# A change to a kernel

A Trainium2 kernel in Tile. Each change is traced through the code before it is run; then its result is given, and at the end why.

## The inputs

From the reference program:

~~~python
D_MODEL = 1024
BATCH = 1
SEQ = 1024
DEPTH = 1
D_MIX = D_MODEL
POOL_WINDOWS = (2, 4, 8, 16)
POOL_GROUPS = len(POOL_WINDOWS)
POOL_CH = 64
POOL_WIDTH = POOL_GROUPS * POOL_CH
MAX_WIN = max(POOL_WINDOWS)
HGRN_WIDTH = D_MIX - POOL_WIDTH
HGRN_HEAD_DIM = 128
HGRN_HEADS = HGRN_WIDTH // HGRN_HEAD_DIM
CHUNK = 64
D_FF = 4 * D_MODEL
RMS_EPS = 1e-5
IN_WIDTH = POOL_WIDTH + 4 * HGRN_WIDTH
kernel_name = "hymba_pool_hgrn2_hybrid"
_drawn_inputs = setup_inputs
def setup_inputs(seed: int = 0) -> dict:
    key = jax.random.key(seed)
    ks = jax.random.split(key, 12)
    f32 = jnp.float32
    x = jax.random.normal(ks[0], (BATCH, SEQ, D_MODEL), f32)
    norm_mix_g = 1.0 + 0.05 * jax.random.normal(ks[1], (DEPTH, D_MODEL), f32)
    w_in = jax.random.normal(ks[2], (DEPTH, D_MODEL, IN_WIDTH), f32) * D_MODEL ** -0.5
    pool_w = jax.random.normal(ks[3], (DEPTH, POOL_GROUPS, POOL_CH, POOL_CH), f32) * POOL_CH ** -0.5
    pool_scale = 1.0 + 0.1 * jax.random.normal(ks[4], (DEPTH, POOL_WIDTH), f32)
    hgrn_lb_logits = 0.5 * jax.random.normal(ks[5], (DEPTH, HGRN_WIDTH), f32)
    hgrn_norm_g = 1.0 + 0.05 * jax.random.normal(ks[6], (DEPTH, HGRN_WIDTH), f32)
    w_out = jax.random.normal(ks[7], (DEPTH, D_MIX, D_MODEL), f32) * D_MIX ** -0.5
    norm_mlp_g = 1.0 + 0.05 * jax.random.normal(ks[8], (DEPTH, D_MODEL), f32)
    w_up = jax.random.normal(ks[9], (DEPTH, D_MODEL, D_FF), f32) * D_MODEL ** -0.5
    w_down = jax.random.normal(ks[10], (DEPTH, D_FF, D_MODEL), f32) * D_FF ** -0.5
    final_norm_g = 1.0 + 0.05 * jax.random.normal(ks[11], (D_MODEL,), f32)
    return {"x": x, "norm_mix_g": norm_mix_g, "w_in": w_in, "pool_w": pool_w,
            "pool_scale": pool_scale, "hgrn_lb_logits": hgrn_lb_logits,
            "hgrn_norm_g": hgrn_norm_g, "w_out": w_out, "norm_mlp_g": norm_mlp_g,
            "w_up": w_up, "w_down": w_down, "final_norm_g": final_norm_g}
def setup_inputs(seed=0):
    import zlib
    import numpy as np
    out = dict(_drawn_inputs(seed))
    spreads = {}
    factors = {}
    for name, (base, spread) in spreads.items():
        noise = np.random.default_rng([zlib.crc32(name.encode()), seed]).standard_normal(out[name].shape)
        drawn = base * np.exp(spread * noise) if base else spread * noise
        out[name] = __import__('jax').numpy.asarray(drawn.astype(out[name].dtype))
    for name, factor in factors.items():
        out[name] = (out[name] * factor).astype(out[name].dtype)
    return out
~~~

## The kernel

This version passes the check below.

~~~python
from contextlib import ExitStack
import numpy as np
import concourse.bass as bass
import concourse.tile as tile
from concourse import mybir
from concourse.masks import make_identity
from concourse._compat import with_exitstack
F32 = mybir.dt.float32
F32R = mybir.dt.float32r
BF16 = mybir.dt.bfloat16
U8 = mybir.dt.uint8
AF = mybir.ActivationFunctionType
ALU = mybir.AluOpType
P = 128
S = 1024
D = 1024
NT = S // P
KT = D // P
POOL_W = 256
HW = 768
NH = 6
D_FF = 4096
EPS = 1e-5
WINDOWS = (2, 4, 8, 16)
PAD = 16
MIXED_AT = 3
LAGS = {"start": 9, "near": (3, 0), "level": 4, "64": 2, "keys": 3, "updates": 2, "output": 4}
WARM_UP = 14
MIX_ORDER = (2, 3, 4, 5, 6, 0, 1, 7)
LEVELS = (1, 2, 4, 8, 16, 32)
FF_GROUP = 4
N_GROUPS = D_FF // (P * FF_GROUP)
def storage_tile(chunk):
    return chunk // 2 + chunk % 2 * (NT // 2)
def storage_rows():
    order = np.empty((NT, P), np.int64)
    for c in range(NT):
        chunk = np.arange(c * P, (c + 1) * P)
        order[storage_tile(c)] = chunk[::-1] if c % 2 else chunk
    return order.reshape(S)
@with_exitstack
def kernel_body(
    ctx: ExitStack,
    tc: tile.TileContext,
    x: bass.AP,
    x_t: bass.AP,
    norm_mix_g: bass.AP,
    w_in: bass.AP,
    pool_w: bass.AP,
    pool_scale: bass.AP,
    hgrn_lb_logits: bass.AP,
    hgrn_norm_g: bass.AP,
    w_out: bass.AP,
    norm_mlp_g: bass.AP,
    w_up: bass.AP,
    w_down: bass.AP,
    final_norm_g: bass.AP,
    masks_in: bass.AP,
    pool_const: bass.AP,
    out: bass.AP,
):
    nc = tc.nc
    pe, act, dve, pool = nc.tensor, nc.scalar, nc.vector, nc.gpsimd
    const = ctx.enter_context(tc.tile_pool(name="const", bufs=1))
    big = ctx.enter_context(tc.tile_pool(name="big", bufs=4))
    psd = ctx.enter_context(tc.tile_pool(name="psd", bufs=3, space=bass.MemoryType.PSUM))
    pss = ctx.enter_context(tc.tile_pool(name="pss", bufs=2, space=bass.MemoryType.PSUM))
    psm = ctx.enter_context(tc.tile_pool(name="psm", bufs=3, space=bass.MemoryType.PSUM))
    def dense_ps(name):
        return psd.tile([P, 512], F32, tag="dense", name=name)
    def score_ps(name):
        return pss.tile([P, 512], F32, tag="score", name=name)
    def misc_ps(name):
        return psm.tile([P, 512], F32, tag="misc", name=name)
    ident = const.tile([P, P], F32, name="ident")
    make_identity(nc, ident)
    dmask = const.tile([P, 32], U8, name="dmask")
    lmask = const.tile([P, len(LEVELS) * 2, NT // 2, 32], U8, name="lmask")
    ones = const.tile([P, 32], F32, name="ones")
    pconst = const.tile([P, 2, PAD + 1], F32, name="pconst")
    nhalf = const.tile([P, NT], F32, name="nhalf")
    pool.memset(nhalf, -0.5)
    junk = const.tile([P, 512], BF16, name="junk")
    g1 = const.tile([P, KT], F32, name="g1")
    pscale = const.tile([P, 2], F32, name="pscale")
    hg = const.tile([P, NH], F32, name="hg")
    lbl = const.tile([P, NH], F32, name="lbl")
    lb = const.tile([P, NH], F32, name="lb")
    om = const.tile([P, NH], F32, name="om")
    pw = const.tile([P, 2, P], F32, name="pw")
    def bcast_row(row, name):
        t = const.tile([P, D], F32, tag="gb", name=name)
        nc.sync.dma_start(t, row.partition_broadcast(P))
        return t
    def split(hi, lo, src):
        act.copy(hi, src)
        dve.tensor_tensor(out=lo, in0=src, in1=hi.bitcast(F32), op=ALU.subtract)
    def mm3(ps, lhs, rhs, start, stop):
        (lh, ll), (rh, rl) = lhs, rhs
        pe.matmul(ps, lh, rh, start=start, stop=False)
        pe.matmul(ps, lh, rl, start=False, stop=False)
        pe.matmul(ps, ll, rh, start=False, stop=stop)
    def rstd_of(ss, n, width, small, name):
        ms = small.tile([P, n], F32, tag="ms", name=f"ms_{name}")
        dve.tensor_scalar(ms, ss, 1.0 / width, EPS, op0=ALU.mult, op1=ALU.add)
        r = small.tile([P, n], F32, tag="rstd", name=f"rstd_{name}")
        pool.tensor_tensor(out=r, in0=ms, in1=nhalf[:, :n], op=ALU.pow)
        return r
    def transposed(src, hi, lo, col, name):
        for b in range(2):
            pt = misc_ps(f"pt_{name}_{b}")
            for j in range(4):
                pe.transpose(pt[:, j * P:(j + 1) * P], src[:, (4 * b + j) * P:(4 * b + j + 1) * P], ident)
            pv = pt.rearrange("p (j t) -> p j t", j=4)
            split(hi[:, 4 * b:4 * b + 4, col:col + P], lo[:, 4 * b:4 * b + 4, col:col + P], pv)
    def big_pair(name):
        return [
            tuple(big.tile([P, KT, 512], F32R, tag="big", name=f"{name}_{part}{h}") for part in ("hi", "lo"))
            for h in range(2)
        ]
    small = ctx.enter_context(tc.tile_pool(name="small", bufs=4))
    wring = {"raw": [], "split": [], "n": 0}
    wring["raw"] += [ctx.enter_context(tc.tile_pool(name="wraw", bufs=2))] * 2
    wring["split"] += [ctx.enter_context(tc.tile_pool(name="wsplit", bufs=4))] * 4
    def load_w(src, shape, name, queue=nc.sync):
        n = wring["n"]
        wring["n"] += 1
        raw = wring["raw"][n % len(wring["raw"])].tile([P, *shape], F32, tag="raw", name=f"raw_{name}")
        queue.dma_start(raw, src)
        pool_ = wring["split"][n % len(wring["split"])]
        hi = pool_.tile([P, *shape], F32R, tag="whi", name=f"whi_{name}")
        lo = pool_.tile([P, *shape], F32R, tag="wlo", name=f"wlo_{name}")
        split(hi, lo, raw)
        return hi, lo
    w_in_v = w_in[0].rearrange("(j p) c -> p j c", p=P)
    w_up_v = w_up[0].rearrange("(j p) c -> p j c", p=P)
    mixp = tc.alloc_tile_pool(name="mixp", bufs=NH, side="right")
    mix = [None] * KT
    with ExitStack() as pa:
        ha = pa.enter_context(tc.tile_pool(name="ha", bufs=2))
        HALF = S // 2
        V0 = POOL_W + 2 * HW
        def strided(t, offset, dims):
            ap = t[:, :] if len(t.shape) == 2 else t.rearrange("p a b -> p (a b)")
            return bass.AP(ap.tensor, ap.offset + offset, [ap.ap[0], *[list(d) for d in dims]])
        def queries(t, m):
            return strided(t, m, [(HALF - m, 2), (2 * m, HALF // (2 * m)), (1, m)])
        def keys(t, m):
            return strided(t, 0, [(HALF + m, 2), (2 * m, HALF // (2 * m)), (1, m)])
        def sibling(t, of_keys, m):
            n = HALF // m
            off, step = (1, n - 1) if of_keys else (0, n + 1)
            return strided(t, off, [(step, 2), (2, n // 2), (0, m)])
        def v_weights(pair):
            c0 = V0 + pair * 256
            return [load_w(w_in_v[:, 4 * b:4 * b + 4, c0:c0 + 256], [4, 256], f"v{pair}_{b}") for b in range(2)]
        warm = small.tile([P, 1], F32, tag="ss", name="warm")
        act.activation(warm, nhalf[:, :1], AF.Square)
        act.dma_start(g1, norm_mix_g)
        dve.memset(junk, 0.0)
        for i in range(WARM_UP):
            pe.matmul(score_ps(f"warm_{i}"), junk[:, :P], junk, start=True, stop=True)
        x_t_v = x_t.rearrange("(j p) t -> p j t", p=P)
        def load_xt(h, b, tag, bufs=2):
            t = ha.tile([P, 2, HALF], F32, tag=tag, name=f"xt_{h}_{b}", bufs=bufs)
            nc.sync.dma_start(t, x_t_v[:, 2 * b:2 * b + 2, h * HALF:(h + 1) * HALF])
            return t
        def load_rows(i):
            t = ha.tile([P, D], F32, tag=("T", "Kn")[i % 2], name=f"xn_{i}", bufs=1)
            nc.sync.dma_start(t, x[0, i * P:(i + 1) * P, :])
            return t
        scores = ha.tile([P, NT, P], F32, name="scores", tag="scores", bufs=1)
        hT = big_pair("hT")
        vts = {}
        pool.memset(pw, 0.0)
        pool.memset(scores, 0.0)
        rms_col = const.tile([P, NT], F32, name="rms_col")
        rms_row = const.tile([P, S], F32, tag="gb", name="rms_row")
        def split_xt(t, h, b):
            for e in range(2):
                j = 2 * b + e
                hi, lo = hT[h][0][:, j, :], hT[h][1][:, j, :]
                act.activation(hi, t[:, e, :], AF.Copy, scale=g1[:, j:j + 1])
                dve.scalar_tensor_tensor(
                    out=lo, in0=t[:, e, :], scalar=g1[:, j:j + 1], in1=hi.bitcast(F32), op0=ALU.mult, op1=ALU.subtract
                )
        def row_scales(h, tiles):
            ss = small.tile([P, 4], F32, tag="sso", name=f"ssx_{h}")
            for i, t in enumerate(tiles):
                squares = ha.tile([P, D], BF16, tag="pair", name=f"squares_{h}_{i}", bufs=3)
                act.activation(squares, t, AF.Square, accum_out=ss[:, i:i + 1])
            ms = small.tile([P, 4], F32, tag="ms", name=f"msx_{h}")
            dve.tensor_scalar(ms, ss, 1.0 / D, EPS, op0=ALU.mult, op1=ALU.add)
            r = rms_col[:, 4 * h:4 * h + 4]
            pool.tensor_tensor(out=r, in0=ms, in1=nhalf[:, :4], op=ALU.pow)
            rb = ha.tile([P, 4, P], F32, tag="pair", name=f"rb_{h}", bufs=3)
            dve.tensor_copy(rb, r[:, :, None].to_broadcast([P, 4, P]))
            pt = misc_ps(f"pt_rms_{h}")
            for i in range(4):
                pe.transpose(pt[:, i * P:(i + 1) * P], rb[:, i, :], ident)
            act.copy(rms_row[:, h * HALF:(h + 1) * HALF], pt)
        def finish(work):
            while True:
                try:
                    next(work)
                except StopIteration as end:
                    return end.value
        def dense_V(pair, ws, i):
            if i == 0:
                for hd in (2 * pair, 2 * pair + 1):
                    vts[hd] = ha.tile([P, NT, P], F32, tag="V", name=f"V_{hd}", bufs=3)
            ps = dense_ps(f"ps_v{pair}_{i}")
            for e in range(2):
                h, c = hT[(i + e) // 4], ((i + e) % 4) * P
                for j in range(KT):
                    w = ws[j // 4]
                    mm3(
                        ps[:, e * 256:(e + 1) * 256],
                        (h[0][:, j, c:c + P], h[1][:, j, c:c + P]),
                        (w[0][:, j % 4, :], w[1][:, j % 4, :]),
                        j == 0, j == KT - 1,
                    )
                    if j % 2:
                        yield
            return ps
        def scaled_V(pair, ps, i):
            for hd in range(2):
                for e in range(2):
                    act.activation(
                        vts[2 * pair + hd][:, i + e, :], ps[:, e * 256 + hd * P:e * 256 + (hd + 1) * P],
                        AF.Copy, scale=rms_col[:, i + e:i + e + 1],
                    )
        def col_tile(c0, name):
            return load_w(w_in_v[:, :, c0:c0 + P], [KT, P], name)
        def dense_T(dst, w, h, name):
            ps = dense_ps(f"ps_{name}_{h}")
            for j in range(KT):
                mm3(ps, (w[0][:, j, :], w[1][:, j, :]), (hT[h][0][:, j, :], hT[h][1][:, j, :]), j == 0, j == KT - 1)
                yield
            rv, pv = rms_row[:, h * HALF:(h + 1) * HALF], ps
            if len(dst.shape) == 3:
                rv, pv = rv.rearrange("p (c t) -> p c t", t=P), pv.rearrange("p (c t) -> p c t", t=P)
            dve.tensor_tensor(out=dst, in0=pv, in1=rv, op=ALU.mult)
            return ps
        def gated(t, w, h, name):
            sl = t[:, h * HALF:(h + 1) * HALF]
            ps = yield from dense_T(sl, w, h, name)
            act.activation(ps, sl, AF.Sigmoid)
            dve.tensor_tensor(out=sl, in0=ps, in1=sl, op=ALU.mult)
        def forget(f, k, w, h, hd):
            f, k = (t[:, h * HALF:(h + 1) * HALF] for t in (f, k))
            yield from dense_T(k, w, h, f"f{hd}")
            act.activation(f, k, AF.Sigmoid)
            act.activation(k, k, AF.Sigmoid, scale=-1.0)
            dve.tensor_scalar(k, k, om[:, hd:hd + 1], None, op0=ALU.mult)
            pool.tensor_scalar(f, f, om[:, hd:hd + 1], lb[:, hd:hd + 1], op0=ALU.mult, op1=ALU.add)
        def head_tiles(hd):
            return [ha.tile([P, S], F32, tag=tag, name=f"{tag}_{hd}") for tag in "QFK"]
        def gate_input(hd):
            return ha.tile([P, S], F32, tag="G", name=f"g_{hd}", bufs=1)
        def q_weights(hd):
            return col_tile(POOL_W + hd * P, f"q_{hd}")
        def f_weights(hd):
            return col_tile(POOL_W + HW + hd * P, f"f{hd}")
        xts, xns, w0 = {}, [], []
        for b, tag in enumerate("QQKK"):
            xts[0, b] = load_xt(0, b, tag)
            split_xt(xts[0, b], 0, b)
            if b < 2:
                c0 = V0
                w0.append(load_w(w_in_v[:, 4 * b:4 * b + 4, c0:c0 + 256], [4, 256], f"v0_{b}"))
        xns = [load_rows(i) for i in range(4)]
        wq = q_weights(0)
        for b, tag in enumerate("FFGS"):
            xts[1, b] = load_xt(1, b, tag, 2 if tag == "F" else 1)
            if b == 1:
                wf = f_weights(0)
            split_xt(xts[1, b], 1, b)
        xns += [load_rows(i) for i in range(4, NT)]
        pool.memset(ones, 1.0)
        mraw = ha.tile([P, len(LEVELS) * 2 + 1, 32], mybir.dt.int32, tag="Kn", name="mraw", bufs=1)
        nc.sync.dma_start(mraw, masks_in)
        nc.sync.dma_start(pconst, pool_const)
        nc.sync.dma_start(pscale, pool_scale)
        nc.sync.dma_start(hg, hgrn_norm_g)
        nc.sync.dma_start(lbl, hgrn_lb_logits)
        for k in range(2):
            for e in range(2):
                nc.sync.dma_start(pw[e * 64:(e + 1) * 64, k, e * 64:(e + 1) * 64], pool_w[0, 2 * k + e])
        for li in range(0, 2 * len(LEVELS), 2):
            act.copy(lmask[:, li:li + 2], mraw[:, li:li + 2, None, :].to_broadcast([P, 2, NT // 2, 32]))
        act.copy(dmask, mraw[:, 2 * len(LEVELS), :])
        mx = small.tile([P, NH], F32, tag="lbt", name="lb_shift")
        dve.tensor_tensor(out=mx, in0=lbl, in1=lbl, op=ALU.subtract)
        ex = small.tile([P, NH], F32, tag="lbt", name="lb_exp")
        act.activation(ex, mx, AF.Exp)
        rc = small.tile([P, NH], F32, tag="lbt", name="lb_rcp")
        dve.reciprocal(rc, ex)
        sm = small.tile([P, NH], F32, tag="lbt", name="lb_soft")
        dve.tensor_tensor(out=sm, in0=ex, in1=rc, op=ALU.mult)
        dve.tensor_tensor(out=lb, in0=sm, in1=sm, op=ALU.subtract)
        dve.tensor_scalar(om, lb, -1.0, 1.0, op0=ALU.mult, op1=ALU.add)
        q, f, k = head_tiles(0)
        for h in range(2):
            vps = [finish(dense_V(0, w0, i)) for i in (4 * h, 4 * h + 2)]
            row_scales(h, xns[4 * h:4 * h + 4])
            for e, ps in enumerate(vps):
                scaled_V(0, ps, 4 * h + 2 * e)
            finish(gated(q, wq, h, "q_0"))
            finish(forget(f, k, wf, h, 0))
        def column_sums(ps, terms, cols):
            for g in range(4):
                pe.matmul(ps[g * 32:(g + 1) * 32, cols], ones, terms[:, :, g, :], start=True, stop=True)
        def hgrn(hd, q, f, k, vt):
            sc = scores
            d0 = ha.tile([P, S], F32, tag="pair", name=f"d0_{hd}", bufs=3)
            dve.tensor_tensor(out=d0, in0=q, in1=k, op=ALU.mult)
            dve.tensor_tensor(out=q, in0=q, in1=f, op=ALU.mult)
            d1 = ha.tile([P, HALF], F32, tag="pair", name=f"d1_{hd}", bufs=3)
            dve.tensor_tensor(
                out=d1.rearrange("p (a n m) -> p a n m", a=2, m=1), in0=queries(q, 1), in1=keys(k, 1), op=ALU.mult
            )
            dec = ha.tile([P, S], F32, tag="T", name=f"dec_{hd}", bufs=1)
            t_m, off = deepen(q, k, f, dec, 0, 1)
            ps = score_ps(f"sc_{hd}_near")
            yield LAGS["near"][0]
            column_sums(ps, d0.rearrange("p (c g x) -> p c g x", g=4, x=32), slice(0, 256))
            yield LAGS["near"][1]
            column_sums(ps, d1.rearrange("p (c g x) -> p c g x", g=4, x=16), slice(256, 384))
            for g in range(4):
                pr = slice(g * 32, (g + 1) * 32)
                dve.copy_predicated(
                    sc[pr, :, pr], dmask[pr, None, :].to_broadcast([32, NT, 32]),
                    ps[pr, :256].rearrange("p (c x) -> p c x", x=32),
                )
                dve.copy_predicated(
                    strided(sc[pr], 1 + g * 32, [(HALF - 1, 2), (P, NT // 2), (2, 16)]),
                    lmask[pr, 0:2, :, g % 2 * 16:g % 2 * 16 + 16],
                    ps[pr, 256:384].rearrange("p (a c x) -> p a c x", a=2, x=16),
                )
            for li, m in enumerate(LEVELS[1:], 1):
                if m > 2:
                    t_m, off = deepen(q, k, t_m, dec, off, m // 2)
                kq = ha.tile([P, 2, HALF], F32, tag="pair", name=f"kq_{hd}_{m}", bufs=3)
                ks, qs = kq[:, 0, :], kq[:, 1, :].rearrange("p (a j x) -> p a j x", a=2, x=P // 2)
                act.copy(strided(ks, 0, [(m, 2), (2 * m, HALF // (2 * m)), (1, m)]), keys(k, m))
                act.copy(qs.rearrange("p a j (n m) -> p a (j n) m", m=m), queries(q, m))
                yield LAGS["level"]
                ps = score_ps(f"sc_{hd}_{m}")
                for c in range(NT // 2):
                    for g in range(2):
                        pe.matmul(
                            strided(ps[g * 64:(g + 1) * 64], c * 32, [(128, 2), (1, 32)]),
                            ks[:, c * P + g * 64:c * P + (g + 1) * 64], qs[:, :, c, g * 32:(g + 1) * 32],
                            start=True, stop=True,
                        )
                for g in range(2):
                    pr = slice(g * 64, (g + 1) * 64)
                    for a in range(2):
                        dve.copy_predicated(
                            strided(sc[pr], g * 64 + (a * HALF or m), [(P, NT // 2), (2 * m, 32 // m), (1, m)]),
                            lmask[pr, 2 * li + a, :, :].rearrange("p j (n m) -> p j n m", m=m),
                            ps[pr, a * P:(a + 1) * P].rearrange("p (j n m) -> p j n m", j=NT // 2, m=m),
                        )
            t_m, off = deepen(q, k, t_m, dec, off, 32)
            yield LAGS["64"]
            ps = score_ps(f"sc_{hd}_64")
            for i in (0, 4, 1, 5, 2, 6, 3, 7):
                a = i // 4 * 64
                pe.matmul(
                    ps[a:a + 64, i * 64:(i + 1) * 64], k[:, i * P + a:i * P + a + 64],
                    q[:, i * P + 64 - a:i * P + P - a], start=True, stop=True,
                )
            act.copy(sc[:64, :4, 64:], ps[:64, :256].rearrange("p (c t) -> p c t", c=4))
            act.copy(sc[64:, 4:, :64], ps[64:, 256:].rearrange("p (c t) -> p c t", c=4))
            t_m, off = deepen(q, k, t_m, dec, off, 64)
            kn = ha.tile([P, NT, P], F32, tag="Kn", name=f"kn_{hd}", bufs=1)
            st = ha.tile([P, NT, P], F32, tag="S", name=f"st_{hd}", bufs=1)
            yield LAGS["keys"]
            for b in range(2):
                pt = misc_ps(f"ptk_{hd}_{b}")
                for c in range(4 - b):
                    t0 = (4 * b + c) * P
                    pe.transpose(pt[:, c * P:(c + 1) * P], k[:, t0:t0 + P], ident)
                act.copy(kn[:, 4 * b:4 * b + 4 - b, :], pt[:, :(4 - b) * P].rearrange("p (c t) -> p c t", c=4 - b))
            yield LAGS["updates"]
            pus = []
            for b in range(2):
                pu = misc_ps(f"pu_{hd}_{b}")
                for c in range(4 - b):
                    i = 4 * b + c
                    pe.matmul(pu[:, c * P:(c + 1) * P], kn[:, i, :], vt[:, i, :], start=True, stop=True)
                pus.append(pu)
            for c in range(NT - 1):
                i, nxt = storage_tile(c), storage_tile(c + 1)
                u = pus[i // 4][:, (i % 4) * P:(i % 4 + 1) * P]
                if c == 0:
                    dve.tensor_copy(st[:, nxt, :], u)
                else:
                    dve.scalar_tensor_tensor(
                        out=st[:, nxt, :], in0=st[:, i, :], scalar=t_m[:, i:i + 1], in1=u, op0=ALU.mult, op1=ALU.add,
                    )
            yield LAGS["output"]
            on = ha.tile([P, NT, P], F32, tag="Kn", name=f"on_{hd}", bufs=1)
            for b in range(2):
                po = misc_ps(f"po_{hd}_{b}")
                for c in range(4):
                    i = 4 * b + c
                    pe.matmul(po[:, c * P:(c + 1) * P], sc[:, i, :], vt[:, i, :], start=True, stop=i == 0)
                    if i:
                        pe.matmul(po[:, c * P:(c + 1) * P], q[:, i * P:(i + 1) * P], st[:, i, :], start=False, stop=True)
                ss = small.tile([P, 4], F32, tag="sso", name=f"sso_{hd}_{b}")
                for c in range(4):
                    act.activation(junk[:, :P], po[:, c * P:(c + 1) * P], AF.Square, accum_out=ss[:, c:c + 1])
                r = rstd_of(ss, 4, P, small, f"o_{hd}_{b}")
                dve.tensor_tensor(
                    out=on[:, 4 * b:4 * b + 4, :], in0=po.rearrange("p (c t) -> p c t", c=4),
                    in1=r[:, :, None].to_broadcast([P, 4, P]), op=ALU.mult,
                )
            return on
        def deepen(q, k, t_m, dec, off, m):
            n = S // (2 * m)
            dve.tensor_tensor(out=queries(q, m), in0=queries(q, m), in1=sibling(t_m, False, m), op=ALU.mult)
            dve.tensor_tensor(out=keys(k, m), in0=keys(k, m), in1=sibling(t_m, True, m), op=ALU.mult)
            tv = t_m.rearrange("p (n two) -> p n two", two=2)
            nxt = dec[:, off:off + n]
            dve.tensor_tensor(out=nxt, in0=tv[:, :, 0], in1=tv[:, :, 1], op=ALU.mult)
            return nxt, off + n
        def mixed(hd, on, gate):
            t = mixp.tile([P, S], F32, tag="mix", name=f"mix_{2 + hd}")
            for b in range(2):
                pt = misc_ps(f"pto_{hd}_{b}")
                for c in range(4):
                    pe.transpose(pt[:, c * P:(c + 1) * P], on[:, 4 * b + c, :], ident)
                sl = slice(b * 512, (b + 1) * 512)
                dve.scalar_tensor_tensor(
                    out=t[:, sl], in0=pt, scalar=hg[:, hd:hd + 1], in1=gate[:, sl], op0=ALU.mult, op1=ALU.mult
                )
            mix[2 + hd] = t
        def by_chunk(ap, h):
            v = ap.rearrange("p (c two t) -> p c two t", two=2, t=P)[:, :, h, :]
            return v[:, :, ::-1] if h else v
        def pool_input(kt):
            u = ha.tile([P, S], F32, tag="GQ"[kt], name=f"u_{kt}", bufs=1 + kt)
            w = col_tile(kt * P, f"pool{kt}")
            for h in range(2):
                yield from dense_T(by_chunk(u, h), w, h, f"pool{kt}")
            wins = [ha.tile([P, S], F32, tag=tag, name=f"win{tag}_{kt}") for tag in "KF"]
            prev = u
            for lev in range(2 * kt + 2):
                sh = 1 << lev
                w = wins[lev % 2]
                dve.tensor_copy(w[:, :sh], prev[:, :sh])
                dve.tensor_tensor(out=w[:, sh:], in0=prev[:, sh:], in1=prev[:, :S - sh], op=ALU.add)
                prev = w
            for e in range(2):
                pr = slice(e * 64, (e + 1) * 64)
                w = wins[e]
                dve.tensor_tensor(out=w[pr, :PAD], in0=w[pr, :PAD], in1=pconst[pr, kt, :PAD], op=ALU.mult)
                dve.scalar_tensor_tensor(
                    out=u[pr, :], in0=w[pr, :], scalar=pconst[pr, kt, PAD:], in1=u[pr, :],
                    op0=ALU.mult, op1=ALU.subtract,
                )
            return u
        def pool_output(kt, u):
            t = ha.tile([P, S], F32, tag="V", name=f"mix_{kt}", bufs=3)
            for b in range(2):
                ps = misc_ps(f"psp_{kt}_{b}")
                pe.matmul(ps, pw[:, kt, :], u[:, b * 512:(b + 1) * 512], start=True, stop=True)
                for h in range(2):
                    c0 = h * 512 + b * 256
                    dve.tensor_scalar(
                        t[:, c0:c0 + 256].rearrange("p (c t) -> p c t", t=P), by_chunk(ps, h),
                        pscale[:, kt:kt + 1], None, op0=ALU.mult,
                    )
            mix[kt] = t
        def beside(hd):
            if hd + 1 < NH:
                heads[hd + 1] = q, f, k = head_tiles(hd + 1)
                wq = q_weights(hd + 1)
                for h in range(2):
                    yield from gated(q, wq, h, f"q_{hd + 1}")
                wf = f_weights(hd + 1)
                for h in range(2):
                    yield from forget(f, k, wf, h, hd + 1)
                if hd % 2 == 1:
                    pair = (hd + 1) // 2
                    vw = v_weights(pair)
                    for i in range(0, NT, 2):
                        ps = yield from dense_V(pair, vw, i)
                        scaled_V(pair, ps, i)
            else:
                u0 = yield from pool_input(0)
                u1 = yield from pool_input(1)
            gates[hd] = g = gate_input(hd)
            wg = col_tile(POOL_W + 3 * HW + hd * P, f"g_{hd}")
            for h in range(2):
                yield from gated(g, wg, h, f"g_{hd}")
                if hd + 1 == NH:
                    pool_output(h, (u0, u1)[h])
        heads, gates = {0: (q, f, k)}, {}
        with tc.manual_schedule(engines={mybir.EngineType.PE}):
            chain = hgrn(0, *heads[0], vts[0])
            lag = next(chain) + LAGS["start"]
            for hd in range(NH):
                work = beside(hd)
                step = 0
                while lag is not None:
                    for _ in range(lag):
                        next(work, None)
                    if step == MIXED_AT and hd:
                        mixed(hd - 1, on, gates[hd - 1])
                    step += 1
                    try:
                        lag = next(chain)
                    except StopIteration as end:
                        on, lag = end.value, None
                if hd + 1 < NH:
                    chain = hgrn(hd + 1, *heads[hd + 1], vts[hd + 1])
                    lag = next(chain)
                finish(work)
            mixed(NH - 1, on, gates[NH - 1])
        def row_block(src, r0, n, c0, name):
            return load_w(src[r0 * P:(r0 + n) * P, c0:c0 + 512].rearrange("(j p) c -> p j c", p=P), [n, 512], name)
        def out_weights(dh):
            blocks = [None] * (KT // 2)
            for j in MIX_ORDER[:-1:2]:
                blocks[j // 2] = row_block(w_out[0], j // 2 * 2, 2, dh * 512, f"wo_{dh}_{j // 2}")
            return blocks
        ws = out_weights(0)
        mT = big_pair("mT")
        for h in range(2):
            for j in MIX_ORDER:
                split(mT[h][0][:, j, :], mT[h][1][:, j, :], mix[j][:, h * 512:(h + 1) * 512])
    mixp.release()
    with ExitStack() as pb:
        xb = pb.enter_context(tc.tile_pool(name="xb", bufs=8, reuse_waits="tile"))
        wring["raw"].append(pb.enter_context(tc.tile_pool(name="wraw_b", bufs=1, reuse_waits="tile")))
        wring["split"] += [pb.enter_context(tc.tile_pool(name="wsplit_b", bufs=2, reuse_waits="tile"))] * 2
        hb = pb.enter_context(tc.tile_pool(name="hb", bufs=1, side="right", reuse_waits="tile"))
        xs = []
        for i in range(NT):
            t = xb.tile([P, D], F32, tag="x", name=f"x_{i}")
            nc.sync.dma_start(t, x[0, i * P:(i + 1) * P, :])
            xs.append(t)
        g2 = bcast_row(norm_mlp_g, "g2")
        sss = [small.tile([P, 2], F32, tag="ss2", name=f"ss2_{i}", bufs=8) for i in range(NT)]
        def rstd_of_parts(parts, name):
            for n, ss in enumerate(parts):
                t = small.tile([P, 1], F32, tag="part", name=f"ms{n}_{name}", bufs=8)
                if n == 0:
                    dve.tensor_scalar(t, ss, 1.0 / D, EPS, op0=ALU.mult, op1=ALU.add)
                else:
                    dve.scalar_tensor_tensor(out=t, in0=ss, scalar=1.0 / D, in1=ms, op0=ALU.mult, op1=ALU.add)
                ms = t
            r = small.tile([P, 1], F32, tag="rstd", name=f"rstd_{name}")
            pool.tensor_tensor(out=r, in0=ms, in1=nhalf[:, :1], op=ALU.pow)
            return r
        hns = []
        def mlp_input(i):
            transposed(hns[i], *h2T[i // 4], (i % 4) * P, f"h2_{i}")
        h2T = None
        for dh in range(2):
            if dh:
                ws = out_weights(dh)
            cs = slice(dh * 512, (dh + 1) * 512)
            pso = {}
            for i in range(NT):
                ahead = [i] if i > 1 else [0, 1] if i == 0 else []
                for e in ahead:
                    pso[e] = dense_ps(f"ps_o_{dh}_{e}")
                for n, j in enumerate(MIX_ORDER):
                    w = ws[j // 2]
                    for e in ahead:
                        m, c = mT[e // 4], (e % 4) * P
                        mm3(pso[e], (m[0][:, j, c:c + P], m[1][:, j, c:c + P]), (w[0][:, j % 2, :], w[1][:, j % 2, :]), n == 0, n == KT - 1)
                ps = pso[i]
                dve.tensor_tensor(out=xs[i][:, cs], in0=ps, in1=xs[i][:, cs], op=ALU.add)
                act.activation(junk, xs[i][:, cs], AF.Square, accum_out=sss[i][:, dh:dh + 1])
                if dh:
                    r = rstd_of_parts([sss[i][:, e:e + 1] for e in range(2)], f"n2_{i}")
                    hn = hb.tile([P, D], F32, tag="hid", name=f"hn_{i}", bufs=8)
                    dve.scalar_tensor_tensor(out=hn, in0=xs[i], scalar=r, in1=g2, op0=ALU.mult, op1=ALU.mult)
                    hns.append(hn)
                    if i == 4:
                        h2T = big_pair("h2T")
                    for n in {4: (0, 1), 5: (2,), 6: (3,)}.get(i, ()):
                        mlp_input(n)
        gf = bcast_row(final_norm_g[None, :], "gf")
        for g in range(N_GROUPS):
            hid = [
                tuple(hb.tile([P, S], F32R, tag="hid", name=f"hid{part}_{g}_{a}", bufs=8) for part in "hl")
                for a in range(FF_GROUP)
            ]
            wus = [load_w(w_up_v[:, :, (g * FF_GROUP + a) * P:(g * FF_GROUP + a + 1) * P], [KT, P], f"wu_{g}_{a}") for a in range(FF_GROUP)]
            order = [(a, h) for h in range(2) for a in range(FF_GROUP)] if g == 0 else [(a, h) for a in range(FF_GROUP) for h in range(2)]
            for a, h in order:
                ps = dense_ps(f"ps_u_{g}_{a}_{h}")
                w = wus[a]
                for j in range(KT):
                    mm3(ps, (w[0][:, j, :], w[1][:, j, :]), (h2T[h][0][:, j, :], h2T[h][1][:, j, :]), j == 0, j == KT - 1)
                r = hb.tile([P, 512], F32, tag="relu", name=f"relu_{g}_{a}_{h}", bufs=2)
                act.activation(r, ps, AF.Relu)
                sl = slice(h * 512, (h + 1) * 512)
                sq = hb.tile([P, 512], F32, tag="sq", name=f"sq_{g}_{a}_{h}", bufs=2)
                dve.tensor_tensor(out=sq, in0=ps, in1=r, op=ALU.mult)
                split(hid[a][0][:, sl], hid[a][1][:, sl], sq)
                if g == h == 0:
                    for n in ((4,), (5, 6), (7,), ())[a]:
                        mlp_input(n)
            wds = [
                [row_block(w_down[0], g * FF_GROUP + 2 * b, 2, dh * 512, f"wd_{g}_{dh}_{b}") for b in range(2)]
                for dh in range(2)
            ]
            last = g == N_GROUPS - 1
            pieces = [(i, c0, 512) for c0 in (0, 512) for i in range(NT)]
            if last:
                pieces = [(i, c0, n) for i in range(NT) for c0, n in ([(0, 512), (512, 512)] if i + 1 < NT else [(0, 512), (512, 256), (768, 256)])]
            for i, c0, n in pieces:
                cs = slice(c0, c0 + n)
                ps = dense_ps(f"ps_d_{g}_{c0}_{i}")[:, :n]
                c = slice(i * P, (i + 1) * P)
                for a in range(FF_GROUP):
                    w = wds[c0 // 512][a // 2]
                    wc = slice(c0 % 512, c0 % 512 + n)
                    mm3(ps, (hid[a][0][:, c], hid[a][1][:, c]), (w[0][:, a % 2, wc], w[1][:, a % 2, wc]), a == 0, a == FF_GROUP - 1)
                dve.tensor_tensor(out=xs[i][:, cs], in0=ps, in1=xs[i][:, cs], op=ALU.add)
                if not last:
                    continue
                if c0 == 0:
                    sss[i] = []
                    y = [hb.tile([P, 512], F32, tag=tag, name=f"y{tag}_{i}", bufs=2) for tag in ("relu", "sq")]
                ss = small.tile([P, 1], F32, tag="ss3", name=f"ss3_{i}_{c0}")
                act.activation(junk[:, :n], xs[i][:, cs], AF.Square, accum_out=ss)
                sss[i].append(ss)
                dve.tensor_tensor(out=y[c0 // 512][:, wc], in0=xs[i][:, cs], in1=gf[:, cs], op=ALU.mult)
                if c0 + n == D:
                    r = rstd_of_parts(sss[i], f"n3_{i}")
                    dve.tensor_scalar(y[0], y[0], r, None, op0=ALU.mult)
                    act.mul(y[1], y[1], r)
                    for oh in range(2):
                        (nc.sync, act)[oh].dma_start(out[0, i * P:(i + 1) * P, oh * 512:(oh + 1) * 512], y[oh])
_INS = [
    "x", "x_t", "norm_mix_g", "w_in", "pool_w", "pool_scale", "hgrn_lb_logits", "hgrn_norm_g",
    "w_out", "norm_mlp_g", "w_up", "w_down", "final_norm_g",
]
_BY_COLUMN = ["norm_mix_g", "pool_scale", "hgrn_lb_logits", "hgrn_norm_g"]
_OUTS = [((1, S, D), "float32")]
def _constants():
    s, col = np.arange(P)[:, None], np.arange(32)[None, :]
    masks = np.zeros((P, 2 * len(LEVELS) + 1, 32), np.int32)
    for li, m in enumerate(LEVELS):
        for odd in range(2):
            masks[:, 2 * li + odd, :] = s // m == 2 * ((s // 64 * 32 + col) // m) + odd
    masks[:, -1, :] = s % 32 == col
    pc = np.zeros((P, 2, PAD + 1), np.float32)
    for kt in range(2):
        for e in range(2):
            win = WINDOWS[2 * kt + e]
            pc[e * 64:(e + 1) * 64, kt, :PAD] = win / np.minimum(np.arange(PAD) + 1, win)
            pc[e * 64:(e + 1) * 64, kt, PAD] = 1.0 / win
    return {"masks": masks, "pool_const": pc}
def kernel(**inputs):
    import concourse.bacc as _bacc
    import concourse.tile as _tile
    from concourse import mybir as _mybir
    from concourse.bass_utils import run_bass_kernel_spmd as _run
    nc = _bacc.Bacc("TRN2", target_bir_lowering=False, num_devices=1)
    arrays, args = {}, []
    order = storage_rows()
    given = {n: np.ascontiguousarray(inputs[n]) for n in _INS if n != "x_t"}
    given["x"] = np.ascontiguousarray(given["x"][:, order])
    given["x_t"] = np.ascontiguousarray(given["x"][0].T)
    for n in _BY_COLUMN:
        given[n] = np.ascontiguousarray(given[n].reshape(-1, P).T)
    given = {n: given[n] for n in _INS}
    for name, a in {**given, **_constants()}.items():
        arrays[f"in_{name}_dram"] = a
        args.append(nc.dram_tensor(f"in_{name}_dram", a.shape, _mybir.dt.from_np(a.dtype), kind="ExternalInput").ap())
    for i, (shape, dtype) in enumerate(_OUTS):
        dt = _mybir.dt.from_np(np.dtype(dtype))
        args.append(nc.dram_tensor(f"out_{i}_dram", shape, dt, kind="ExternalOutput").ap())
    with _tile.TileContext(nc) as tc:
        kernel_body(tc, *args)
    r = _run(nc, [arrays], core_ids=[0])
    return np.ascontiguousarray(r.results[0]["out_0_dram"][:, np.argsort(order)])
~~~

## The check

Each version is built for the chip and then run in the instruction-level simulator with its race detector on. The run must end, and the outputs must be finite and agree with the reference within bounds. A version can fail by a data race, a semaphore race, a deadlock, NaN or inf, wrong values, a read of memory that it has not written, or a refusal by the build. The simulator fills memory that was never written with NaN and refuses most reads of bytes that still belong to an earlier tile. Tile gives a tile its slot at its first write; tiles of one tag take their slots in the order in which the code first writes them, while other ready work may be reordered; a deadlock over slots is found when the kernel is built.

## Change 1, to the kernel above

~~~diff
--- before.py
+++ after.py
@@ -25,7 +25,7 @@
 PAD = 16
 MIXED_AT = 3
 LAGS = {"start": 9, "near": (3, 0), "level": 4, "64": 2, "keys": 3, "updates": 2, "output": 4}
-WARM_UP = 14
+WARM_UP = 8
 MIX_ORDER = (2, 3, 4, 5, 6, 0, 1, 7)
 LEVELS = (1, 2, 4, 8, 16, 32)
 FF_GROUP = 4
@@ -122,14 +122,17 @@
     wring = {"raw": [], "split": [], "n": 0}
     wring["raw"] += [ctx.enter_context(tc.tile_pool(name="wraw", bufs=2))] * 2
     wring["split"] += [ctx.enter_context(tc.tile_pool(name="wsplit", bufs=4))] * 4
-    def load_w(src, shape, name, queue=nc.sync):
+    def w_tiles(shape, name):
         n = wring["n"]
         wring["n"] += 1
         raw = wring["raw"][n % len(wring["raw"])].tile([P, *shape], F32, tag="raw", name=f"raw_{name}")
-        queue.dma_start(raw, src)
         pool_ = wring["split"][n % len(wring["split"])]
         hi = pool_.tile([P, *shape], F32R, tag="whi", name=f"whi_{name}")
         lo = pool_.tile([P, *shape], F32R, tag="wlo", name=f"wlo_{name}")
+        return raw, hi, lo
+    def load_w(src, shape, name):
+        raw, hi, lo = w_tiles(shape, name)
+        nc.sync.dma_start(raw, src)
         split(hi, lo, raw)
         return hi, lo
     w_in_v = w_in[0].rearrange("(j p) c -> p j c", p=P)
@@ -163,7 +166,9 @@
         x_t_v = x_t.rearrange("(j p) t -> p j t", p=P)
         def load_xt(h, b, tag, bufs=2):
             t = ha.tile([P, 2, HALF], F32, tag=tag, name=f"xt_{h}_{b}", bufs=bufs)
-            nc.sync.dma_start(t, x_t_v[:, 2 * b:2 * b + 2, h * HALF:(h + 1) * HALF])
+            for e in range(2 if h == b == 0 else 1):
+                js = slice(e, e + 1) if h == b == 0 else slice(0, 2)
+                nc.sync.dma_start(t[:, js], x_t_v[:, 2 * b + js.start:2 * b + js.stop, h * HALF:(h + 1) * HALF])
             return t
         def load_rows(i):
             t = ha.tile([P, D], F32, tag=("T", "Kn")[i % 2], name=f"xn_{i}", bufs=1)
@@ -264,11 +269,14 @@
             return col_tile(POOL_W + HW + hd * P, f"f{hd}")
         xts, xns, w0 = {}, [], []
         for b, tag in enumerate("QQKK"):
+            if b % 2 == 0:
+                raw, hi, lo = w_tiles([4, 256], f"v0_{b // 2}")
+                w0.append((hi, lo))
+            js = slice(b % 2 * 2, b % 2 * 2 + 2)
+            nc.sync.dma_start(raw[:, js], w_in_v[:, 2 * b:2 * b + 2, V0:V0 + 256])
+            split(hi[:, js], lo[:, js], raw[:, js])
             xts[0, b] = load_xt(0, b, tag)
             split_xt(xts[0, b], 0, b)
-            if b < 2:
-                c0 = V0
-                w0.append(load_w(w_in_v[:, 4 * b:4 * b + 4, c0:c0 + 256], [4, 256], f"v0_{b}"))
         xns = [load_rows(i) for i in range(4)]
         wq = q_weights(0)
         for b, tag in enumerate("FFGS"):
~~~

### Trace

1. The diff, hunk by hunk.
   - `WARM_UP` goes from 14 to 8. It touches the PSUM tag "score" (2 slots), `junk`, and PE.
   - `load_w` is cut in two: `w_tiles` takes the `wring` index and the tiles tagged "raw", "whi" and "wlo", while `load_w` adds the DMA and `split`. The `queue` parameter is gone.
   - `load_xt` sends the tile for h=0, b=0 as two DMAs, and every other tile as one.
   - The first loop over "QQKK" loads and splits the V weights of pair 0 in four pieces, each ahead of an x tile. Before, whole tiles were loaded after the x tiles of b=0 and b=1.

2. The warm-up. `for i in range(WARM_UP): pe.matmul(score_ps(f"warm_{i}"), junk[:, :P], junk, start=True, stop=True)` now makes tiles warm_0 to warm_7. They alternate over two one-bank slots (512 fp32 = 2 KiB). Does any later code count on an even or larger number of tiles? The next "score" tile is `sc_0_near`, which takes whichever slot is released. No instruction reads a warm tile, so no value can change. Could a bit left by fewer matmuls matter? The PSUM page of the Trainium skill says a matmul without first_mm adds where has_written is set. The near-score matmuls come from `column_sums`, each with `start=True, stop=True`, so none builds on warm-up state. `dve.memset(junk, 0.0)` still stands before the first read of `junk`. What remains is clock warmth, which is time only.

3. Callers of `load_w`. Does any pass a queue? The calls are in `v_weights`, `col_tile`, `row_block` and the `wus` list. Each gives source, shape and name. None gives a fourth argument, so the new signature fits, and all of them used the default `nc.sync` before.

4. The `wring` index. Old order: v0_0 gets n=0, v0_1 gets n=1, q_0 gets 2, f0 gets 3. New order: b=0 calls `w_tiles` for v0_0 (n=0), b=1 does not, b=2 calls for v0_1 (n=1), then `q_weights(0)` gets n=2. The numbers are equal, and the phase-B pools join later at the same counts, so the pool of every later tile is unchanged.

5. Indices of the weight pieces, run by hand.
   - b=0: `js` = 0:2, raw v0_0 columns 0:2 from `w_in_v[:, 0:2, V0:V0 + 256]`.
   - b=1: `js` = 1*2 : 4 = 2:4 of the same raw v0_0, source 2:4.
   - b=2: new tiles, `b // 2` = 1, `js` = 0:2, source 4:6.
   - b=3: `js` = 2:4, source 6:8.

   The consumer takes `w = ws[j // 4]` and `w[0][:, j % 4, :]`. Contraction tile 5 reads v0_1 column 1, which came from source row block 5. Contraction tile 3 reads v0_0 column 3, from block 3. `V0` is 256 + 1536 = 1792, the same base that the removed `c0 = V0` gave. Are all four columns of each of hi and lo written? The pieces 0:2 and 2:4 cover them, so no NaN column stays for `dense_V`.

6. `w0`. `w0.append((hi, lo))` runs at b=0 and b=2, before the writes are traced. Does that matter? The list only holds the tile objects, and the first reader, `finish(dense_V(0, w0, i))`, stands after the whole loop. At b=1 the names `raw, hi, lo` still point to v0_0: `split_xt` and `load_xt` bind their own locals, since `hi, lo = hT[h][0][:, j, :], ...` is inside a function. The outer names are therefore not overwritten between b=0 and b=1.

7. Operands of the new `split`. `act.copy(hi[:, js], raw[:, js])` is SBUF fp32 to SBUF float32r, [128, 2, 256] on both sides. `dve.tensor_tensor(out=lo, in0=src, in1=hi.bitcast(F32), ...)` gets a sliced AP, and a bitcast of a sliced AP already occurs in `split_xt`, on `hT[h][0][:, j, :]`. Both inputs start at partition 0, one quadrant, which meets the warning on the VectorE page about two SBUF inputs. The slices start at column 2, byte 2048 of the tile, aligned to 4.

8. Order between the pieces. DMA of piece 1 writes raw[:, 2:4] while the split of piece 0 may read raw[:, 0:2]. Are these the same bytes? They are 0 to 2047 against 2048 to 4095 per partition: disjoint. Within a piece, ACT reads after its DMA, and DVE reads hi after ACT; Tile tracks both as read-after-write on the tile. The DMA page warns that two DMAs on one queue are not ordered, but here no DMA reads or rewrites another's bytes.

9. `load_xt`. For h=0, b=0: `range(2)`; e=0 gives `js` 0:1 and source `2 * 0 + 0 : 0 + 1`; e=1 gives 1:2 and source 1:2. Each moves [128, 1, 512]. For h=0, b=1 the chain `h == b == 0` is false, so there is one trip with 0:2 from 2:4. For h=1, b=0 it is false too (1 == 0), one trip, 0:2 from 0:2, columns 512:1024. For h=1, b=3: source 6:8. Both halves of xt_0_0 are filled before `t[:, e, :]` is read, and each half's reader depends on its own DMA.

10. Slots and deadlock. Tag "raw" has two slots: v0_0 is first written at b=0, v0_1 at b=2, q_0 third. q_0 needs v0_0 released, that is after the splits of b=0 and b=1. Do those wait on anything later? They need their own DMAs and the whi/wlo slots; those tags have 4 slots, and v0_0, v0_1, q_0 and f0 fill exactly four with no wait. v0_0 is freed by `dense_V`, whose inputs are `hT` and `w0`, none of which needs a fifth slot. Is a tile's first write now out of order against another of its tag? v0_0 before v0_1 before q_0 holds in call order and in write order. Tags Q, K, F, G and S keep their sequence, since the only moves are of weights against x tiles of other tags.

11. Neighbours. On ACT, piece 0's copy now stands before `act.activation(hi, t[:, e, :], AF.Copy, scale=g1[:, j:j + 1])`. It does not need `g1`, whose DMA is issued earlier by `act.dma_start(g1, norm_mix_g)`. On SP, more DMAs are issued, each with [128, ...] outermost. Space is unchanged, as no tile has a new shape and no tag a new `bufs`.

12. Weighing. The change moves loads and cuts them in pieces, with no new arithmetic: each element still takes one ACT copy and one DVE subtract. The riskiest new access is the second half at b=1 and b=3, written through names bound one trip earlier. It is closed by `js = slice(b % 2 * 2, b % 2 * 2 + 2)` with the source `2 * b:2 * b + 2`, which match the reader's `ws[j // 4]` and `j % 4`. No fault was found on any schedule, so the forecast is a pass with unchanged values.

Verdict before the run: it passes the check (chance of passing: 96 in 100).

### Result

The version passed the check.

## Why change 1 passed

A near version deadlocked:

~~~text
DeadlockException: Deadlock detected!
Tile whi_q_0_192 (needed by I-194, InstTensorCopy from kernel.py::96) is waiting for a slot of tag 'whi' of pool 'wsplit' (bufs=4); all of that tag's slots are held by whi_v0_0_135, whi_v0_1_148, whi_v0_2_160, whi_v0_3_172.
Tile raw_q_1_650 (needed by I-651, InstDMACopy from kernel.py::129) is waiting for a slot of tag 'raw' of pool 'wraw' (bufs=2); all of that tag's slots are held by raw_f0_204, raw_q_0_190.
Tile g2_3663 (needed by I-3664, InstDMACopy from kernel.py::93) is waiting for a slot of tag 'gb' of pool 'const' (bufs=1); all of that tag's slots are held by rms_row_132.
[cut]
~~~

From that version to this one:

~~~diff
--- before.py
+++ after.py
@@ -123,12 +123,15 @@
     wring["raw"] += [ctx.enter_context(tc.tile_pool(name="wraw", bufs=2))] * 2
     wring["split"] += [ctx.enter_context(tc.tile_pool(name="wsplit", bufs=4))] * 4
-    def load_w(src, shape, name, queue=nc.sync):
+    def w_tiles(shape, name):
         n = wring["n"]
         wring["n"] += 1
         raw = wring["raw"][n % len(wring["raw"])].tile([P, *shape], F32, tag="raw", name=f"raw_{name}")
-        queue.dma_start(raw, src)
         pool_ = wring["split"][n % len(wring["split"])]
         hi = pool_.tile([P, *shape], F32R, tag="whi", name=f"whi_{name}")
         lo = pool_.tile([P, *shape], F32R, tag="wlo", name=f"wlo_{name}")
+        return raw, hi, lo
+    def load_w(src, shape, name):
+        raw, hi, lo = w_tiles(shape, name)
+        nc.sync.dma_start(raw, src)
         split(hi, lo, raw)
         return hi, lo
@@ -216,10 +219,9 @@
                 h, c = hT[(i + e) // 4], ((i + e) % 4) * P
                 for j in range(KT):
-                    per = KT // len(ws)
-                    w = ws[j // per]
+                    w = ws[j // 4]
                     mm3(
                         ps[:, e * 256:(e + 1) * 256],
                         (h[0][:, j, c:c + P], h[1][:, j, c:c + P]),
-                        (w[0][:, j % per, :], w[1][:, j % per, :]),
+                        (w[0][:, j % 4, :], w[1][:, j % 4, :]),
                         j == 0, j == KT - 1,
                     )
@@ -268,5 +270,10 @@
         xts, xns, w0 = {}, [], []
         for b, tag in enumerate("QQKK"):
-            w0.append(load_w(w_in_v[:, 2 * b:2 * b + 2, V0:V0 + 256], [2, 256], f"v0_{b}"))
+            if b % 2 == 0:
+                raw, hi, lo = w_tiles([4, 256], f"v0_{b // 2}")
+                w0.append((hi, lo))
+            js = slice(b % 2 * 2, b % 2 * 2 + 2)
+            nc.sync.dma_start(raw[:, js], w_in_v[:, 2 * b:2 * b + 2, V0:V0 + 256])
+            split(hi[:, js], lo[:, js], raw[:, js])
             xts[0, b] = load_xt(0, b, tag)
             split_xt(xts[0, b], 0, b)
~~~

The tightest place is tag "whi" of `wsplit`, four slots. This version calls `w_tiles([4, 256], f"v0_{b // 2}")` only under `if b % 2 == 0`, so the four pieces share two tiles. With `q_0` and `f0` that makes four, and nothing waits.

The near version called `load_w(..., [2, 256], f"v0_{b}")` on each of four trips. Its message shows `whi_q_0_192` waiting while `whi_v0_0_135`, `whi_v0_1_148`, `whi_v0_2_160` and `whi_v0_3_172` hold every slot.

Those tiles are read until `dense_V(0, w0, 6)` in the second trip of `for h in range(2)`. Before that, the first trip runs `gated(q, wq, h, "q_0")`, which reads `whi_q_0`. All of these write PSUM tiles of the one tag "dense", whose first writes keep code order, so `ps_v0_4` and `ps_v0_6` stand behind `ps_q_0_0`. The weights wait for the matmuls, and the matmuls wait for the weights.

The waits of `raw_q_1_650` and `g2_3663` are likely consequences: `raw_q_0_190` and `raw_f0_204` cannot be freed while their splits wait. The rule comes from the message and the check's stated order within a tag. The build stopped, so nothing reached a chip.

The trace in hindsight. The forecast was right. Step 10 decided it: "v0_0, v0_1, q_0 and f0 fill exactly four with no wait" recounts correctly, and the near version has six tiles for the same four slots. Step 10 did not spell out the cycle that a fifth tile would meet, through `gated` between the two trips of `dense_V`. Steps 4 to 6 recount correctly too: `wring` numbers 0 to 3, and columns 0:2 and 2:4 of each tile. The pass settles the doubts over deadlock and unwritten columns in the simulator; chip behaviour is not run.

To carry over. When a load is cut into pieces for earlier arrival, count the tiles live at once per tag up to their last reader, and check whether a reader of the next tile stands before that last reader in an ordered tag; pieces that share a tile add no slots.
